# A change to a kernel

A Trainium2 kernel in raw Bass. Each change is traced through the code before it is run; then its result is given, and at the end why.

## The inputs

From the reference program:

~~~python
D_MODEL = 1024
BATCH = 1
SEQ = 512
DEPTH = 1
D_MIX = D_MODEL
EPS = 1e-6
ROPE_THETA = 10000.0
MLA_HEADS = 8
MLA_QK_NOPE = 64
MLA_QK_ROPE = 32
MLA_QK_DIM = MLA_QK_NOPE + MLA_QK_ROPE
MLA_V_DIM = 64
MLA_Q_RANK = 256
MLA_KV_RANK = 128
MLA_WIDTH = MLA_HEADS * MLA_V_DIM
ATTN_BLOCK = 128
RET_HEADS = 8
RET_HEAD_DIM = 64
RET_WIDTH = RET_HEADS * RET_HEAD_DIM
RET_CHUNK = 128
IN_SPLITS = (
    MLA_Q_RANK,
    MLA_KV_RANK,
    MLA_QK_ROPE,
    RET_WIDTH, RET_WIDTH, RET_WIDTH, RET_WIDTH,
)
IN_COLS = sum(IN_SPLITS)
PEER_HEADS = 8
PEER_N_KEYS = 128
PEER_N_EXPERTS = PEER_N_KEYS * PEER_N_KEYS
PEER_KEY_DIM = 256
PEER_HALF = PEER_KEY_DIM // 2
PEER_TOPK = 16
PEER_TOKEN_BLOCK = 128
D_MIX_2 = D_MODEL
DA_HEADS = 4
DA_HEAD_DIM = 64
DA_VAL_DIM = 2 * DA_HEAD_DIM
DA_QK = DA_HEADS * 2 * DA_HEAD_DIM
DA_WIDTH = DA_HEADS * DA_VAL_DIM
ML_HEADS = 4
ML_HEAD_DIM = (D_MIX_2 - DA_WIDTH) // ML_HEADS
ML_WIDTH = ML_HEADS * ML_HEAD_DIM
ML_CONV = 4
ML_CHUNK = 64
def setup_inputs(seed=0):
    out = dict(first_inputs(seed))
    for name, value in second_inputs(seed + 1).items():
        if name != "x":
            out[name + "_2"] = value
    return out
def setup_inputs(seed=0):
    import zlib
    import numpy as np
    out = dict(_drawn_inputs(seed))
    spreads = {}
    factors = {'g_q_norm': 4.183,
     'da_lambda_2': 3.204,
     'da_subln_g_2': 3.056,
     'ml_conv_b_2': 3.594,
     'ml_norm_g_2': 4.397,
     'norm_x_g_2': 7.05,
     'norm_mem_g_2': 7.979,
     'b_router_group_2': 53.416,
     'b_router_expert_2': 44.504,
     'norm_final_g_2': 7.564,
     'norm_ffn_g_2': 8.0}
    for name, (base, spread) in spreads.items():
        noise = np.random.default_rng([zlib.crc32(name.encode()), seed]).standard_normal(out[name].shape)
        drawn = base * np.exp(spread * noise) if base else spread * noise
        out[name] = jnp.asarray(drawn.astype(out[name].dtype))
    for name, factor in factors.items():
        out[name] = (out[name] * factor).astype(out[name].dtype)
    return out
~~~

## The kernel

This version passes the check below. Parts that the changes do not touch are left out, as marked.

~~~python
from contextlib import ExitStack, contextmanager
import numpy as np
import concourse.bass as bass
from concourse import mybir
F32 = mybir.dt.float32
F32R = mybir.dt.float32r
I32 = mybir.dt.int32
U32 = mybir.dt.uint32
ALU = mybir.AluOpType
ACT = mybir.ActivationFunctionType
AX_X = mybir.AxisListType.X
P = 128
T = 512
TT = T // P
D = 1024
# ... lines 16 to 19 left out
BANK = 512
# ... lines 21 to 30 left out
DA_H, DV_W = 4, 128
# ... lines 32 to 36 left out
NE = NG * EG
FE = 512
FC = FE // P
CAP = T
# ... lines 41 to 60 left out
def stage(nc, names):
    sems = {n: nc.alloc_semaphore(fresh(n)) for n in names.split()}
    if PAST:
        nc.clear_and_free_semaphores(list(PAST))
    PAST[:] = sems.values()
    with nc.Block() as block:
        yield block, sems
class Core:
    def __init__(self, nc, ctx, a):
        self.nc, self.a = nc, a
        self.bank = [ctx.enter_context(nc.psum_tensor(f"bank{i}", [P, BANK], F32)) for i in range(8)]
        def sb(name, shape, dt=F32):
            return ctx.enter_context(nc.sbuf_tensor(name, shape, dt))
# ... lines 74 to 85 left out
        self.ht = sb("ht", [P, DC, T])
# ... lines 87 to 89 left out
        self.rows_stored = nc.alloc_semaphore("rows_stored")
# ... lines 91 to 96 left out
        self.ring = [self.ring_ctx.enter_context(self.nc.sbuf_tensor(fresh("ring"), [P, DC, BANK], F32)) for _ in range(RING)]
        self.w_hi, self.w_lo = (self.ring_ctx.enter_context(self.nc.sbuf_tensor(fresh(n), [P, DC, BANK], F32R)) for n in ("w_hi", "w_lo"))
    def plan(self, w, c0, cols, groups=TT):
        rows = w.shape[0]
# ... lines 101 to 213 left out
def prelude(g, proj, ada_in, ada_acc, c_act, col, trig, ada_loaded, ada_used):
    nc, a = g.nc, g.a
    with ExitStack() as ctx:
        def sb(name, shape, dt=F32):
            return ctx.enter_context(nc.sbuf_tensor(name, shape, dt))
# ... lines 219 to 223 left out
        gain = sb("gain", [P, DC])
# ... lines 225 to 315 left out
def project(g, proj, ada_in, ada_acc, c_act, col, gate_row, trig, ada_loaded, ada_used):
    nc, a = g.nc, g.a
    pos_f, ang, turn, turn_i, over = trig
    units = [(c0, n) for c0, n in [(0, C_RQ)] + [(C_RQ + i * BANK, BANK) for i in range(4)]]
    with ExitStack() as ctx:
        bias = ctx.enter_context(nc.sbuf_tensor("bias2", [P, 16], F32))
        gain = ctx.enter_context(nc.sbuf_tensor("gain2", [P, DC], F32))
# ... lines 323 to 426 left out
def retention(g, proj):
# ... lines 428 to 430 left out
    with ExitStack() as ctx:
        def sb(name, shape, dt=F32):
            return ctx.enter_context(nc.sbuf_tensor(name, shape, dt))
# ... lines 434 to 437 left out
        gain = sb("ret_gain", [P, BANK])
# ... lines 439 to 529 left out
class Attention:
    def __init__(self, g, ctx, units, scale, s):
        self.g, self.units, self.scale, self.s = g, units, scale, s
        def sb(name, shape):
            return ctx.enter_context(g.nc.sbuf_tensor(fresh(name), shape, F32))
# ... lines 535 to 577 left out
    def dve(self, dve):
        g, s, units = self.g, self.s, self.units
        step = InOrder(dve, s["at_dve"])
# ... lines 581 to 595 left out
        def finish(u, inverted):
            v, out = units[u][4:]
            step.need(inverted)
            dve.wait_ge(s["at_summed"], u + 1)
            dve.tensor_scalar(out, g.bank[4 + u % 2][:, 0:v[0].shape[-1]], self.inv[:, u:u + 1], None, ALU.mult).then_inc(s["at_out"], 1)
# ... lines 601 to 631 left out
def latent_attention(g, proj):
# ... lines 633 to 638 left out
    with ExitStack() as ctx:
        def sb(name, shape, dt=F32):
            return ctx.enter_context(nc.sbuf_tensor(name, shape, dt))
# ... lines 642 to 644 left out
        with ExitStack() as early:
            def eb(name, shape, dt=F32):
                return early.enter_context(nc.sbuf_tensor(name, shape, dt))
# ... lines 648 to 762 left out
class NextNorm:
    SEMS = " f_gain f_sq f_root f_rs f_xn f_flipped f_act f_dve"
    def __init__(self, g, ctx, s, xn, summed, first_sum, bank0, scale=None, shift=None, gain_src=None):
        self.g, self.s, self.xn, self.summed, self.first_sum, self.bank0 = g, s, xn, summed, first_sum, bank0
        self.gain_src, self.shift = gain_src, shift
        def sb(name, shape):
            return ctx.enter_context(g.nc.sbuf_tensor(fresh(name), shape, F32))
# ... lines 770 to 920 left out
def norm_transposed(g, scale, shift, local, source=None, gain_src=None, keep=None, upto=0, tiles=TT, dst=None,
# ... lines 922 to 925 left out
    gain = None
    if gain_src is not None:
        gain = gain_keep if gain_keep is not None else local.enter_context(nc.sbuf_tensor(fresh("nt_gain"), [P, DC], F32))
# ... lines 929 to 1040 left out
class Memory:
    SEMS = " q_in q_sq q_root q_rs q_xn q_flipped q_out q_stored"
    FIRST_BANK, BANKS = 3, 5
    def __init__(self, g, ctx, s, first_unit, kt_out, v_out):
        self.g, self.s, self.first_unit, self.kt_out, self.v_out = g, s, first_unit, kt_out, v_out
        def sb(name, shape):
            return ctx.enter_context(g.nc.sbuf_tensor(name, shape, F32))
        MT = MEM // P
        self.rows = sb("mem_rows", [P, MT, D])
# ... lines 1050 to 1053 left out
        self.gain = sb("mem_gain", [P, DC])
# ... lines 1055 to 1117 left out
PICKS = PH * TOPK
# ... lines 1119 to 1134 left out
        for par in range(2):
# ... lines 1136 to 1150 left out
def choose_experts(g, top_v, top_i, key1_t, key2_t, gate_t, rows_at, rows_gate, first_unit, mem_kt, mem_v, early_gel):
    nc = g.nc
    with ExitStack() as ctx:
        def sb(name, shape, dt=F32):
            return ctx.enter_context(nc.sbuf_tensor(name, shape, dt))
# ... lines 1156 to 1268 left out
def spread_gates(g, key1_t, key2_t, gate_t, gates, early_gel):
# ... lines 1270 to 1273 left out
    with ExitStack() as ctx:
        def sb(name, shape, dt=F32):
            return ctx.enter_context(nc.sbuf_tensor(name, shape, dt))
# ... lines 1277 to 1339 left out
def experts(g, gates, early_gel, rows_at, rows_gate, acc):
# ... lines 1341 to 1356 left out
    with ExitStack() as ctx:
        def sb(name, shape, dt=F32):
            return ctx.enter_context(nc.sbuf_tensor(name, shape, dt))
# ... lines 1360 to 1375 left out
        with stage(nc, names + " j_zero j_hhi j_hlo j_uhi j_ulo j_vhi j_vlo j_a j_gelu j_w j_whi j_wlo j_o "
# ... lines 1377 to 1407 left out
            def _(pool):
                pool.memset(acc[:, :], 0.0).then_inc(s["j_zero"], 1)
                for n in range(2 * PICKS):
                    if n >= RINGS:
                        pool.wait_ge(s["j_used"], n - RINGS + 1)
                    table = a["u_rows"] if n < PICKS else a["expert_v"][0]
                    pool.indirect_dma_start(out=got[:, n % RINGS, :], out_offset=None, in_=table,
                                            in_offset=bass.IndirectOffsetOnAxis(ap=rows_at[:, n % PICKS:n % PICKS + 1], axis=0)
# ... lines 1416 to 1541 left out
def close_first(g, acc, gate):
    nc, a = g.nc, g.a
    with ExitStack() as ctx:
        gain = ctx.enter_context(nc.sbuf_tensor("final_gain", [P, D], F32))
# ... lines 1546 to 1576 left out
def project_second(g, tok, mv, conv, mi, mf, first_unit):
    nc, a = g.nc, g.a
    with ExitStack() as ctx:
        def sb(name, shape, dt=F32):
            return ctx.enter_context(nc.sbuf_tensor(name, shape, dt))
        raw = sb("conv_in", [P, 4, T])
# ... lines 1583 to 1585 left out
        with stage(nc, "l_par l_raw l_conv l_cdone l_tok l_small l_ones l_dve l_rot" + Products.SEMS) as (block, s):
# ... lines 1587 to 1610 left out
            def _(act):
# ... lines 1612 to 1614 left out
                for c in range(8):
# ... lines 1616 to 1620 left out
                    act.activation(raw[:, c % 4, :], g.bank[n % 6][:, :], ACT.Copy).then_inc(s["l_raw"], 1)
# ... lines 1622 to 1640 left out
            def _(dve):
                products.dve(dve)
                dve.wait_ge(s["l_par"], 48)
                for c in range(8):
                    dve.wait_ge(s["l_raw"], c + 1)
                    dve.tensor_scalar(conv[:, c, :], raw[:, c % 4, :], taps[:, 3, c:c + 1], cbias[:, c:c + 1], ALU.mult, ALU.add).then_inc(s["l_conv"], 1)
# ... lines 1647 to 1654 left out
                for half in range(4):
                    dve.wait_ge(s["l_tok"], 4 if half < 2 else 8)
                    v = tok[:, :, half * 256:(half + 1) * 256].rearrange("p i (h w) -> p i h w", w=RD)
                    rotate(dve, step, v[:, :, :, 0:HALF], v[:, :, :, HALF:RD], g.cos[:, 1].unsqueeze(2).to_broadcast(shape),
                           g.sin[:, 1].unsqueeze(2).to_broadcast(shape), tmp)
                dve.sem_inc(s["l_rot"], 1)
def differential(g, tok):
    nc, a = g.nc, g.a
    q, k, v, y = tok[:, :, 0:BANK], tok[:, :, BANK:2 * BANK], tok[:, :, 2 * BANK:3 * BANK], tok[:, :, 0:BANK]
    qt, kt = g.ht[:, 0:4, :], g.ht[:, 4:8, :]
# ... lines 1665 to 1667 left out
    with ExitStack() as ctx:
        def sb(name, shape, dt=F32):
            return ctx.enter_context(nc.sbuf_tensor(name, shape, dt))
# ... lines 1671 to 1677 left out
        gain = sb("subln", [P, DV_W])
        ms, rms, rs = (sb(n, [P, TT * DA_H]) for n in ("da_ms", "da_rms", "da_rs"))
        with stage(nc, "m_par m_dve m_lam m_lexp flipped flip_out m_s0 m_s1 m_max m_e0 m_e1 m_a m_t m_pt m_o m_y m_sq m_root m_gain") as (block, s):
            @block.sync
            def _(sp):
                sp.dma_start(lv[:, :, :], a["da_lambda_2"][0:1].rearrange("o j w -> o (j w)").partition_broadcast(P)).then_inc(s["m_par"], 16)
                sp.dma_start(gain[:, :], a["da_subln_g_2"][0:1, :].partition_broadcast(P)).then_inc(s["m_par"], 16)
# ... lines 1685 to 1724 left out
            def _(act):
                act.wait_ge(s["m_lam"], 1)
                act.activation(nlam[:, :], dots[:, :], ACT.Exp).then_inc(s["m_lexp"], 1)
                for n in range(8):
                    act.wait_ge(s["flipped"], n + 1)
                    act.activation(g.ht[:, n, :], g.bank[n % 4][:, :], ACT.Copy, scale=RD ** -0.5 if n < 4 else 1.0).then_inc(s["flip_out"], 1)
# ... lines 1731 to 1759 left out
            def _(dve):
# ... lines 1761 to 1806 left out
                step(dve.tensor_scalar(gain[:, :], gain[:, :], 1.0 - LAM0, None, ALU.mult))
                step(dve.tensor_tensor(yv, yv, rs[:, :].rearrange("p (i h) -> p i h", h=DA_H).unsqueeze(3).to_broadcast(whole), ALU.mult))
                step(dve.tensor_tensor(yv, yv, gain[:, :].unsqueeze(1).unsqueeze(1).to_broadcast(whole), ALU.mult))
def mlstm(g, tok, mv, conv, mi, mf):
# ... lines 1811 to 1813 left out
    with ExitStack() as ctx:
        def sb(name, shape, dt=F32):
            return ctx.enter_context(nc.sbuf_tensor(name, shape, dt))
# ... lines 1817 to 1823 left out
        gain = sb("ml_gain", [P, BANK])
        den, neg, mu, var, rms, rs = (sb(n, [P, TT, ML_H]) for n in ("ml_den", "ml_neg", "ml_mu", "ml_var", "ml_rms", "ml_rs"))
        ones_row, absf, ex, logs, cum, run = row
        with stage(nc, "n_par n_pool n_sel n_abs n_exp n_log n_dve n_u n_m n_em n_em2 n_t n_tc n_mb n_gap n_e n_diag n_s n_sd n_o n_y n_sq n_root n_gate") as (block, s):
            @block.sync
            def _(sp):
                sp.dma_start(gain[:, :], a["ml_norm_g_2"][0:1, :].partition_broadcast(P)).then_inc(s["n_par"], 16)
# ... lines 1831 to 1850 left out
            def _(dve):
# ... lines 1852 to 1879 left out
                step(dve.tensor_tensor(num, num, neg[:].unsqueeze(3).to_broadcast(whole), ALU.mult))
                step(dve.tensor_reduce(mu[:], num, AX_X, ALU.add))
                step(dve.tensor_scalar(mu[:], mu[:], 1.0 / ML_D, None, ALU.mult))
                step(dve.tensor_tensor(num, num, mu[:].unsqueeze(3).to_broadcast(whole), ALU.subtract))
# ... lines 1884 to 1888 left out
                step(dve.tensor_tensor(num, num, rs[:].unsqueeze(3).to_broadcast(whole), ALU.mult))
                dve.wait_ge(s["n_par"], 16)
                step(dve.tensor_tensor(num, num, gain[:, :].rearrange("p (h w) -> p h w", w=ML_D).unsqueeze(1).to_broadcast(whole), ALU.mult))
# ... lines 1892 to 1926 left out
            def _(pe):
# ... lines 1928 to 1932 left out
                def rows(h):
# ... lines 1934 to 1946 left out
                rows(0)
                rows(1)
                pe.wait_ge(s["n_tc"], 2)
                for h in range(ML_H):
# ... lines 1951 to 1955 left out
                    if h + 2 < ML_H:
                        rows(h + 2)
# ... lines 1958 to 1960 left out
def cross_attention(g, first_unit, mem_kt, mem_v, x_rows):
# ... lines 1962 to 1964 left out
    with ExitStack() as ctx:
        def sb(name, shape, dt=F32):
            return ctx.enter_context(nc.sbuf_tensor(name, shape, dt))
# ... lines 1968 to 1970 left out
        with ExitStack() as local, stage(nc, "p_out p_kv" + Products.SEMS) as (block, s):
# ... lines 1972 to 2000 left out
        with stage(nc, ATTN_SEMS) as (block, s):
# ... lines 2002 to 2011 left out
            @block.scalar
            def _(act):
                at.act(act)
        with ExitStack() as local:
            rows = qt[:, :, :].rearrange("p k t -> p (k t)").rearrange("p (i d) -> p i d", d=D)
            mix_out(g, lambda k: y[:, :, k * P:(k + 1) * P], first_unit + 2, None, local, rows, gain_src=a["norm_ffn_g_2"][0], store=x_rows)
# ... lines 2018 to 2024 stand in the diff
            return ctx.enter_context(nc.sbuf_tensor(name, shape, dt))
        logit = sb("logit", [P, TT, RG])
        gl = sb("group_logit", [P, TT, 8])
        g_top, e_top = sb("g_top", [P, TT, 8]), sb("e_top", [P, TT, 8])
        g_at, e_at = sb("g_at", [P, TT, 8], U32), sb("e_at", [P, TT, 8], U32)
        g_num, e_num = sb("g_num", [P, TT, 1]), sb("e_num", [P, TT, 2])
# ... lines 2031 to 2037 left out
        earlier = sb("e_earlier", [P, TT + 1, NE])
        before = sb("strictly_before", [P, P])
        prod = sb("e_prod", [P, 2, TT, NE])
        place = sb("e_place", [P, 2, TT])
        tag_i = sb("tag_i", [P, 2, TT], I32)
        tag = sb("tag", [P, 2, TT])
        tagged = sb("e_tagged", [P, 2, TT, NE])
        at_place = sb("at_place", [P, 2, TT, P])
# ... lines 2046 to 2069 stand in the diff
                flat = [v.rearrange("p i e -> p (i e)") for v in wide]
                pe.wait_ge(s["q_ready"], 1)
                pe.wait_ge(s["q_both"], 1)
                pe.matmul(g.bank[4][:, 0:TT * NE], before[:, :], flat[0], start=True, stop=False)
                pe.wait_ge(s["q_earlier"], 1)
                pe.matmul(g.bank[4][:, 0:TT * NE], g.ones[:, :], flat[1], start=False, stop=True).then_inc(s["q_pos"], 1)
                pe.matmul(g.bank[5][:, 0:NE], g.ones[:, :], earlier[:, TT, :], start=True, stop=True).then_inc(s["q_pos"], 1)
                pe.wait_ge(s["q_tagged"], 1)
                for c in range(2):
                    pe.wait_ge(s["q_place"], c + 1)
# ... lines 2080 to 2082 left out
                last.then_inc(s["q_list"], 1)
            @block.scalar
            def _(act):
                act.wait_ge(s["q_exp"], 1)
                act.activation(ex[:], ex[:], ACT.Exp).then_inc(s["q_exp"], 1)
                act.wait_ge(s["q_exp2"], 1)
                act.activation(ratio[:], ratio[:], ACT.Exp).then_inc(s["q_exp2"], 1)
            @block.vector
            def _(dve):
                step = InOrder(dve, s["q_dve"])
# ... lines 2093 to 2096 left out
                dve.wait_ge(s["q_low"], 1)
# ... lines 2098 to 2101 left out
                dve.tensor_tensor(ex[:], logit[:, :, 0:NG], g_top[:, :, 0:1].to_broadcast([P, TT, NG]), ALU.subtract).then_inc(s["q_exp"], 1)
                step(dve.tensor_copy(g_num[:], g_at[:, :, 0:1]))
                step(dve.tensor_tensor(pick[:], g.iota_p[:, 0:NG].unsqueeze(1).to_broadcast([P, TT, NG]), g_num[:].to_broadcast([P, TT, NG]), ALU.is_equal))
                step(dve.tensor_tensor(cross[:], logit[:, :, NG:RG].rearrange("p i (g e) -> p i e g", e=EG),
                                       pick[:].unsqueeze(2).to_broadcast([P, TT, EG, NG]), ALU.mult))
# ... lines 2107 to 2110 left out
                dve.tensor_tensor(ratio[:], e_top[:, :, 1:2], e_top[:, :, 0:1], ALU.subtract).then_inc(s["q_exp2"], 1)
                step(dve.tensor_copy(e_num[:], e_at[:, :, 0:2]))
                step(dve.scalar_tensor_tensor(e_num[:], g_num[:].to_broadcast([P, TT, 2]), float(EG), e_num[:], ALU.mult, ALU.add))
                for c in range(2):
                    step(dve.tensor_tensor(hit[:, c], g.iota_p[:, 0:NE].unsqueeze(1).to_broadcast([P, TT, NE]),
                                           e_num[:, :, c:c + 1].to_broadcast([P, TT, NE]), ALU.is_equal))
                dve.tensor_tensor(both[:], hit[:, 0], hit[:, 1], ALU.add).then_inc(s["q_both"], 1)
                dve.wait_ge(s["q_both"], 1)
                dve.wait_ge(s["q_ready"], 1)
# ... lines 2120 to 2123 left out
                last.then_inc(s["q_earlier"], 1)
                dve.wait_ge(s["q_tag"], 1)
                dve.tensor_tensor(tagged[:], hit[:], tag[:].unsqueeze(3).to_broadcast([P, 2, TT, NE]), ALU.mult).then_inc(s["q_tagged"], 1)
                dve.wait_ge(s["q_pos"], 1)
                step(dve.tensor_tensor(prod[:].rearrange("p c i e -> p c (i e)"), hit[:].rearrange("p c i e -> p c (i e)"),
                                       g.bank[4][:, 0:TT * NE].unsqueeze(1).to_broadcast([P, 2, TT * NE]), ALU.mult))
                step(dve.tensor_reduce(place[:], prod[:], AX_X, ALU.add))
                for c in range(2):
                    dve.tensor_tensor(at_place[:, c], g.iota_p[:, :].unsqueeze(1).to_broadcast([P, TT, P]),
                                      place[:, c, :].unsqueeze(2).to_broadcast([P, TT, P]), ALU.is_equal).then_inc(s["q_place"], 1)
                step(dve.scalar_tensor_tensor(slot[:, :, :], e_num[:].rearrange("p i c -> p c i"), float(CAP), place[:], ALU.mult, ALU.add))
                dve.wait_ge(s["q_pos"], 2)
                step(dve.tensor_reduce(most[:, :], g.bank[5][:, 0:NE], AX_X, ALU.max))
                step(dve.tensor_scalar(most[:, :], most[:, :], float(P), None, ALU.is_gt))
# ... lines 2138 to 2144 stand in the diff
                step(dve.tensor_scalar(one_plus[:], ratio[:], 1.0, None, ALU.add))
                step(dve.tensor_tensor(one_plus[:], one_plus[:], gw[:], ALU.mult))
                step(dve.reciprocal(weight[:, :, 0:1], one_plus[:]))
                step(dve.tensor_tensor(weight[:, :, 1:2], weight[:, :, 0:1], ratio[:], ALU.mult))
MOE_SEMS = (" r_w1_0 r_w1_1 r_w3_0 r_w3_1 r_w2_0 r_w2_1 r_x0 r_x1 r_st0 r_st1 r_paced r_idx r_xt r_xc r_h1 r_h3"
            " r_act r_z r_zt r_zc r_y r_yc r_zero r_go")
class Experts:
    def __init__(self, g, ctx, s, w13, w2, slots, x_rows, y_rows):
        self.g, self.s, self.w13, self.w2, self.slots = g, s, w13, w2, slots
        self.x_rows, self.y_rows = x_rows, y_rows
        def sb(name, shape, dt=F32):
            return ctx.enter_context(g.nc.sbuf_tensor(fresh(name), shape, dt))
        self.idx = sb("moe_idx", [P, 2], U32)
        self.rows = sb("moe_rows", [P, 2, D])
# ... lines 2159 to 2163 left out
    def load(self, sp, e, n, par, first):
        s, a = self.s, self.g.a
        if not first:
            sp.wait_ge(s["r_h1"], n - 1)
        sp.dma_start(self.w13[par][0][:, :, :], a["w1_2"][0][bass.ds(e, 1)].rearrange("o (p k) n -> p (o k) n", k=DC)).then_inc(s[f"r_w1_{par}"], 16)
        if not first:
            sp.wait_ge(s["r_h3"], n - 1)
        sp.dma_start(self.w13[par][1][:, :, :], a["w3_2"][0][bass.ds(e, 1)].rearrange("o (p k) n -> p (o k) n", k=DC)).then_inc(s[f"r_w3_{par}"], 16)
        if not first:
            sp.wait_ge(s["r_y"], 2 * (n - 1))
        sp.dma_start(self.w2[par][:, :].rearrange("p (k n) -> p k n", k=FC), a["w2_2"][0][bass.ds(e, 1)].rearrange("o (p k) n -> p (o k) n", k=FC)).then_inc(s[f"r_w2_{par}"], 16)
    def gather(self, pool, col, n, par, half, first):
        s = self.s
        if not first:
            pool.wait_ge(s[f"r_x{par}"], half * 16)
            pool.wait_ge(s["r_xt"], 2 * (n - 1))
        pool.tensor_copy(self.idx[:, par:par + 1], self.slots[:, bass.ds(col, 1)]).then_inc(s["r_idx"], 1)
        pool.wait_ge(s["r_idx"], n + 1)
        pool.sem_inc(s["r_paced"], 1)
        pool.indirect_dma_start(out=self.rows[:, par, :], out_offset=None, in_=self.x_rows,
                                in_offset=bass.IndirectOffsetOnAxis(ap=self.idx[:, par:par + 1], axis=0),
                                bounds_check=2 * T - 1, oob_is_err=False).then_inc(s[f"r_x{par}"], 16)
    def flip_rows(self, pe, n, par, half, first):
        s, g = self.s, self.g
        pe.wait_ge(s[f"r_x{par}"], (half + 1) * 16)
        for b in range(2):
            if not first:
                pe.wait_ge(s["r_xc"], 2 * (n - 1) + b + 1)
            for k in range(4):
                last = pe.transpose(g.bank[b][:, k * P:(k + 1) * P], self.rows[:, par, bass.ds(4 * b + k, P, step=DC)], g.ident[:, :])
            last.then_inc(s["r_xt"], 1)
    def up(self, pe, which, n, par, wait, first):
# ... lines 2196 to 2198 left out
        if not first:
            pe.wait_ge(s["r_act"] if which == 1 else s["r_z"], n)
        for k in range(DC):
            last = pe.matmul(g.bank[2 if which == 1 else 3][:, :], self.xt[:, par, k, :], self.w13[par][0 if which == 1 else 1][:, k, :],
                             start=(k == 0), stop=(k == DC - 1))
        last.then_inc(s[f"r_h{which}"], 1)
    def flip_z(self, pe, n, par, first):
        s, g = self.s, self.g
        pe.wait_ge(s["r_z"], n + 1)
        if not first:
            pe.wait_ge(s["r_zc"], n)
        for k in range(FC):
            last = pe.transpose(g.bank[4][:, k * P:(k + 1) * P], self.z[:, par, bass.ds(k, P, step=FC)], g.ident[:, :])
        last.then_inc(s["r_zt"], 1)
    def down(self, pe, n, par, wait, first):
# ... lines 2214 to 2216 left out
        for c in range(2):
            if not first:
                pe.wait_ge(s["r_yc"], 2 * (n - 1) + c + 1)
            for k in range(FC):
                last = pe.matmul(g.bank[5 + c][:, :], self.zt[:, par, k, :], self.w2[par][:, k * D + c * BANK:k * D + (c + 1) * BANK],
                                 start=(k == 0), stop=(k == FC - 1))
            last.then_inc(s["r_y"], 1)
    def act_front(self, act, n, par, early):
        s, g = self.s, self.g
        act.wait_ge(s["r_h1"], n + 1)
        if not early:
            act.wait_ge(s["r_z"], n - 1)
        act.activation(self.sil[:, par, :], g.bank[2][:, :], ACT.Silu).then_inc(s["r_act"], 1)
    def act_back(self, act, n, par, half, early):
        s, g = self.s, self.g
        act.wait_ge(s["r_zt"], n + 1)
        if not early:
            act.wait_ge(s["r_y"], 2 * (n - 1))
        act.activation(self.zt[:, par, :, :].rearrange("p k t -> p (k t)"), g.bank[4][:, :], ACT.Copy).then_inc(s["r_zc"], 1)
        if not early:
            act.wait_ge(s[f"r_st{par}"], half * 16)
        for c in range(2):
            act.wait_ge(s["r_y"], 2 * n + c + 1)
            act.activation(self.y[:, par, c * BANK:(c + 1) * BANK], g.bank[5 + c][:, :], ACT.Copy).then_inc(s["r_yc"], 1)
    def dve_rows(self, dve, n, par, early):
        s, g = self.s, self.g
        if not early:
            dve.wait_ge(s["r_h3"], n - 1)
        for b in range(2):
            dve.wait_ge(s["r_xt"], 2 * n + b + 1)
            dve.tensor_copy(self.xt[:, par, 4 * b:4 * b + 4, :], g.bank[b][:, :].rearrange("p (k t) -> p k t", t=P)).then_inc(s["r_xc"], 1)
    def dve_gate(self, dve, n, par, early):
        s, g = self.s, self.g
        dve.wait_ge(s["r_act"], n + 1)
        dve.wait_ge(s["r_h3"], n + 1)
        if not early:
            dve.wait_ge(s["r_zt"], n - 1)
        dve.tensor_tensor(self.z[:, par, :], g.bank[3][:, :], self.sil[:, par, :], ALU.mult).then_inc(s["r_z"], 1)
    def store(self, pool, n, par):
        s = self.s
        pool.wait_ge(s["r_yc"], 2 * n + 2)
        pool.sem_inc(s["r_paced"], 1)
        pool.indirect_dma_start(out=self.y_rows, out_offset=bass.IndirectOffsetOnAxis(ap=self.idx[:, par:par + 1], axis=0),
                                in_=self.y[:, par, :], in_offset=None,
                                bounds_check=2 * T - 1, oob_is_err=False).then_inc(s[f"r_st{par}"], 16)
def expert_loads():
    order = [(0, 0), (0, 1)]
# ... lines 2264 to 2269 left out
def raw_piece(raw, q):
    j = q % RAW_SLOTS
    return raw[j // PIECES][:, 2 * (j % PIECES):2 * (j % PIECES) + 2, :].rearrange("p k n -> p (k n)")
def load_piece(sp, a, raw, raw_in, q):
    n, kind = EXPERT_LOADS[q // PIECES]
    src = a[("w1_2", "w3_2", "w2_2")[kind]][0, n]
    k = FC if kind == 2 else DC
    at = k // PIECES * (q % PIECES)
# ... lines 2278 to 2284 stand in the diff
        def sb(name, shape, dt=F32):
            return ctx.enter_context(nc.sbuf_tensor(name, shape, dt))
        hi, lo = ([sb(f"ex_w_{n}{i}", [P, CH, D], F32R) for i in range(3)] for n in ("hi", "lo"))
        rows = g.ht[:, 0:4, :].rearrange("p (b k) t -> p b (k t)", b=2)
        y = g.ht[:, 4:8, :].rearrange("p (b k) t -> p b (k t)", b=2)
        xt_hi, xt_lo = sb("row_t_hi", [P, 2, DC, P], F32R), sb("row_t_lo", [P, 2, DC, P], F32R)
# ... lines 2291 to 2298 stand in the diff
            @block.sync
            def _(sp):
                for q in range(RAW_SLOTS, len(EXPERT_LOADS) * PIECES):
                    n, kind = EXPERT_LOADS[(q - RAW_SLOTS) // PIECES]
                    c = q % PIECES
                    if kind == 2:
                        sp.wait_ge(s["r_lo2"], n * CH + c + 1)
                    else:
                        sp.wait_ge(s["r_lo"], up_chunks(n, kind, c))
                    load_piece(sp, a, raw, raw_in, q)
                    if q == PIECES * EXPERT_LOADS.index((LIST_AT - 1, 0)):
                        sp.wait_ge(s["r_sent"], 16 * 2 * TT)
                        sp.dma_start(list_rows[:, :], table.rearrange("(r p) o -> r (p o)", p=P)).then_inc(s["r_rows"], 16)
            @block.gpsimd
            def _(pool):
# ... lines 2314 to 2329 stand in the diff
                pool.wait_ge(s["r_idf"], 1)
                for i in range(TT):
                    for c in range(2):
                        pool.indirect_dma_start(out=table, out_offset=bass.IndirectOffsetOnAxis(ap=slot[:, c, i:i + 1], axis=0),
                                                in_=pair[:, c, i:i + 1], in_offset=None).then_inc(s["r_sent"], 16)
                for n in range(NE):
                    if n + 3 < NE:
                        gather(n + 3)
# ... lines 2338 to 2349 stand in the diff
                        for k in range(4):
                            last = pe.transpose(g.bank[b][:, k * P:(k + 1) * P], rows[:, n % 2, bass.ds(4 * b + k, P, step=DC)], g.ident[:, :])
                        last.then_inc(s["r_xt"], 1)
                def up(n, which):
                    if which == 0:
                        pe.wait_ge(s["r_xlo"], 2 * n + 2)
                    if n:
                        pe.wait_ge(s["r_act" if which == 0 else "r_z"], n)
                    for k in range(DC):
                        if k % 2 == 0:
                            pe.wait_ge(s["r_lo"], up_chunks(n, which, k // 2))
# ... lines 2361 to 2365 left out
                def flip_z(n):
                    pe.wait_ge(s["r_z"], n + 1)
                    if n:
                        pe.wait_ge(s["r_zlo"], n)
                    for k in range(FC):
                        last = pe.transpose(g.bank[4][:, k * P:(k + 1) * P], z[:, bass.ds(k, P, step=FC)], g.ident[:, :])
                    last.then_inc(s["r_zt"], 1)
                def down(n):
                    pe.wait_ge(s["r_zlo"], n + 1)
                    if n:
                        pe.wait_ge(s["r_yc"], 2 * n)
                    for k in range(FC):
                        pe.wait_ge(s["r_lo2"], n * CH + k + 1)
# ... lines 2379 to 2382 left out
                        last.then_inc(s["r_y"], 1)
                flip_rows(0)
                for n in range(NE):
# ... lines 2386 to 2393 left out
                    if n == LIST_AT:
                        pe.wait_ge(s["r_rows"], 16)
                        pe.transpose(g.bank[7][:, 0:P], list_rows[:, :], g.ident[:, :]).then_inc(s["r_flip"], 1)
# ... lines 2397 to 2399 left out
            def _(act):
                def weights_hi(n, kind):
                    u = EXPERT_LOADS.index((n, kind))
                    for c in range(CH):
                        q = u * PIECES + c
                        act.wait_ge(raw_in[q % RAW_SLOTS], (q // RAW_SLOTS + 1) * 16)
                        if n:
                            act.wait_ge(s[used[kind]], (n - 1) * CH + c + 1)
                        act.activation(hi[kind][:, c, :], raw_piece(raw, u * PIECES + c), ACT.Copy).then_inc(s["r_hi"], 1)
                def rows_hi(n):
                    if n >= 2:
                        act.wait_ge(s["r_h3"], (n - 1) * CH)
                    for b in range(2):
                        act.wait_ge(s["r_xt"], 2 * n + b + 1)
                        act.activation(xt_hi[:, n % 2, 4 * b:4 * b + 4, :].rearrange("p k t -> p (k t)"), g.bank[b][:, :], ACT.Copy).then_inc(s["r_xhi"], 1)
                def z_hi(n):
                    act.wait_ge(s["r_zt"], n + 1)
                    if n:
                        act.wait_ge(s["r_y"], FC * n)
# ... lines 2419 to 2425 stand in the diff
                weights_hi(0, 0)
                rows_hi(0)
                weights_hi(0, 1)
                for n in range(NE):
                    act.wait_ge(s["r_h1"], CH * (n + 1))
                    if n:
                        act.wait_ge(s["r_zt"], n)
                    act.activation(z[:, :], g.bank[2][:, :], ACT.Silu).then_inc(s["r_act"], 1)
# ... lines 2434 to 2445 left out
            def _(dve):
                def weights_lo(n, which):
                    u = EXPERT_LOADS.index((n, which))
                    for c in range(CH):
                        dve.wait_ge(s["r_hi"], u * CH + c + 1)
                        dve.tensor_tensor(lo[which][:, c, :], raw_piece(raw, u * PIECES + c), hi[which][:, c, :].bitcast(F32), ALU.subtract).then_inc(s["r_lo"], 1)
                def down_low(n):
                    u = EXPERT_LOADS.index((n, 2))
                    for c in range(CH):
                        dve.wait_ge(s["r_hi"], u * CH + c + 1)
                        dve.tensor_tensor(lo[2][:, c, :], raw_piece(raw, u * PIECES + c), hi[2][:, c, :].bitcast(F32), ALU.subtract).then_inc(s["r_lo2"], 1)
                def rows_lo(n):
                    for b in range(2):
                        at = slice(4 * b, 4 * b + 4)
                        dve.wait_ge(s["r_xhi"], 2 * n + b + 1)
                        dve.tensor_tensor(xt_lo[:, n % 2, at, :].rearrange("p k t -> p (k t)"), g.bank[b][:, :],
                                          xt_hi[:, n % 2, at, :].rearrange("p k t -> p (k t)").bitcast(F32), ALU.subtract).then_inc(s["r_xlo"], 1)
                def z_lo(n):
                    dve.wait_ge(s["r_zhi"], n + 1)
                    dve.tensor_tensor(zt_lo[:, :, :].rearrange("p k t -> p (k t)"), g.bank[4][:, :],
                                      zt_hi[:, :, :].rearrange("p k t -> p (k t)").bitcast(F32), ALU.subtract).then_inc(s["r_zlo"], 1)
# ... lines 2467 to 2469 left out
                for n in range(NE):
# ... lines 2471 to 2475 left out
                    dve.wait_ge(s["r_act"], n + 1)
                    dve.wait_ge(s["r_h3"], CH * (n + 1))
                    dve.tensor_tensor(z[:, :], g.bank[3][:, :], z[:, :], ALU.mult).then_inc(s["r_z"], 1)
                    if n + 1 < NE:
                        weights_lo(n + 1, 1)
                    down_low(n)
                    if n == LIST_AT + 1:
# ... lines 2483 to 2489 stand in the diff
    with ExitStack() as ctx, stage(nc, MOE_SEMS) as (block, s):
        m = Experts(g, ctx, s, w13, w2, slots, x_rows, y_rows)
        def guarded(eng, body):
            flag = eng.value_load(over[0:1, 0:1], min_val=0, max_val=1)
            with eng.If(flag > 0):
                body(eng)
# ... lines 2496 to 2498 left out
        def blocks(eng, each):
            with eng.Fori(0, NE) as e:
                for r in range(MORE):
                    each(e, r, e * MORE + r, e * BLOCKS + r + 1)
        def load(sp):
            with sp.Fori(0, NE) as e:
# ... lines 2505 to 2510 stand in the diff
                m.store(pool, n, 0)
                pool.wait_ge(s["r_st0"], (n + 1) * 16)
                pool.sem_inc(s["r_go"], 1)
            blocks(pool, each)
        def products(pe):
            def each(e, r, n, col):
# ... lines 2517 to 2529 left out
            def each(e, r, n, col):
                m.dve_rows(dve, n, 0, True)
                m.dve_gate(dve, n, 0, True)
            blocks(dve, each)
        @block.sync
        def _(sp):
# ... lines 2536 to 2543 stand in the diff
            guarded(pe, products)
        @block.scalar
        def _(act):
            guarded(act, activations)
# ... lines 2548 to 2554 stand in the diff
            return ctx.enter_context(nc.sbuf_tensor(name, shape, dt))
        got = sb("got", [P, 2, TT, D])
        sq = sb("out_sq", [P, TT, D])
        res = sb("out_rows", [P, TT, D])
        gain = sb("out_gain", [P, D])
        ss, rms, rs = (sb(n, [P, TT]) for n in ("out_ss", "out_rms", "out_rs"))
# ... lines 2561 to 2571 stand in the diff
                    sp.dma_start(rows[:, i, :], res[:, i, :]).then_inc(s["t_stored"], 16)
                sp.wait_ge(s["t_stored"], 16 * TT)
            @block.vector
            def _(dve):
                for n in range(2 * TT):
                    i, c = n // 2, n % 2
                    dve.wait_ge(s[f"t_g{i}"], 32)
                    if n:
                        dve.wait_ge(s["t_add"], n)
                    dve.scalar_tensor_tensor(g.x[:, i, :], got[:, c, i, :], weight[:, i, c:c + 1], g.x[:, i, :], ALU.mult, ALU.add).then_inc(s["t_add"], 1)
                dve.wait_ge(s["t_gain"], 16)
                for i in range(TT):
                    dve.wait_ge(s["t_root"], i + 1)
                    dve.reciprocal(rs[:, i:i + 1], rms[:, i:i + 1]).then_inc(s["t_rs"], 1)
                    dve.wait_ge(s["t_rs"], i + 1)
                    dve.scalar_tensor_tensor(res[:, i, :], g.x[:, i, :], rs[:, i:i + 1], gain[:, :], ALU.mult, ALU.mult).then_inc(s["t_out"], 1)
            @block.scalar
            def _(act):
                for i in range(TT):
                    act.wait_ge(s["t_add"], 2 * i + 2)
                    act.activation(sq[:, i, :], g.x[:, i, :], ACT.Square, accum_out=ss[:, i:i + 1]).then_inc(s["t_sq"], 1)
                    act.wait_ge(s["t_sq"], i + 1)
                    act.activation(rms[:, i:i + 1], ss[:, i:i + 1], ACT.Sqrt, scale=1.0 / D, bias=g.eps[:, :]).then_inc(s["t_root"], 1)
def mixture(g, out, x_rows):
    nc, a = g.nc, g.a
    table = nc.dram_tensor("lists", (NE * CAP, 1), F32).ap()
    y_rows = nc.dram_tensor("moe_y_rows", (2 * T, D), F32).ap()
    g.ring_ctx.close()
    with ExitStack() as ctx:
        def sb(name, shape, dt=F32):
            return ctx.enter_context(nc.sbuf_tensor(name, shape, dt))
        slot = sb("slot", [P, 2, TT], U32)
        weight = sb("pair_weight", [P, TT, 2])
        slots, first_slots = sb("slots", [P, P], U32), sb("first_slots", [P, NE], U32)
# ... lines 2606 to 2619 stand in the diff
    for i in range(4):
        g.plan(a["w_in"][0], C_RQ + i * BANK, BANK)
    for i in range(2):
        g.plan(a["w_out"][0], i * BANK, BANK)
    for i in range(4):
        g.plan(a["w_query"][0], i * BANK, BANK)
# ... lines 2626 to 2636 left out
def second_mixer(g, first_unit):
# ... lines 2638 to 2640 left out
    with ExitStack() as ctx:
        def sb(name, shape, dt=F32):
            return ctx.enter_context(nc.sbuf_tensor(name, shape, dt))
# ... lines 2644 to 2658 left out
def build(nc, a):
    PAST.clear()
    NAMED.clear()
    with ExitStack() as ctx:
# ... lines 2663 to 2666 left out
        def sb(name, shape, dt=F32):
            return first.enter_context(nc.sbuf_tensor(name, shape, dt))
# ... lines 2669 to 2676 left out
        ada_loaded = [nc.alloc_semaphore(f"ada_loaded{i}") for i in range(ADA_SLOTS)]
        ada_used = nc.alloc_semaphore("ada_used")
        with ExitStack() as early:
# ... lines 2680 to 2682 left out
            trig = [early.enter_context(nc.sbuf_tensor(name, shape, dt)) for name, shape, dt in
                    (("pos_f", [P, 2, TT], F32), ("ang", angle, F32), ("turn", angle, F32), ("turn_i", angle, I32), ("over", angle, F32))]
# ... lines 2685 to 2711 left out
        x_rows = nc.dram_tensor("moe_x", (2 * T, D), F32).ap()
        cross_attention(g, 25, mem_kt, mem_v, x_rows)
        mixture(g, a["out"], x_rows)
# ... lines 2715 to 2733 left out
~~~

## The check

Each version is built for the chip and then run in the instruction-level simulator with its race detector on. The run must end, and the outputs must be finite and agree with the reference within bounds. A version can fail by a data race, a semaphore race, a deadlock, NaN or inf, wrong values, a read of memory that it has not written, or a refusal by the build. The simulator fills memory that was never written with NaN and refuses most reads of bytes that still belong to an earlier tile.

## Change 1, to the kernel above

~~~diff
--- before.py
+++ after.py
@@ -2018,7 +2018,12 @@
 RG = NG + NE
 ABSENT = float(1 << 20)
 RAW = 3
-def route(g, begin, table, slot, weight, first_slots, over):
+def gather_rows(pool, g, first_slots, x_rows, x_in, n):
+    rows = g.ht[:, 0:4, :].rearrange("p (b k) t -> p b (k t)", b=2)
+    pool.indirect_dma_start(out=rows[:, n % 2, :], out_offset=None, in_=x_rows,
+                            in_offset=bass.IndirectOffsetOnAxis(ap=first_slots[:, n:n + 1], axis=0),
+                            bounds_check=2 * T - 1, oob_is_err=False).then_inc(x_in[n % 2], 16)
+def route(g, begin, table, slot, weight, first_slots, over, x_rows, x_in):
     nc = g.nc
     with ExitStack() as ctx:
         def sb(name, shape, dt=F32):
@@ -2046,24 +2051,27 @@
         absent = sb("absent", [P, NE])
         zero = sb("zeros", [P, P])
         most = sb("most", [P, 1])
-        with stage(nc, "q_pool q_low q_ready q_tag q_zero q_dve q_exp q_exp2 q_both q_earlier q_pos q_tagged q_place q_list q_clear") as (block, s):
+        with stage(nc, "q_pool q_low q_ready q_tag q_zero q_dve q_exp q_exp2 q_both q_earlier q_pos q_tagged q_place q_list q_clear q_first") as (block, s):
             @block.sync
             def _(sp):
+                sp.wait_ge(s["q_zero"], 1)
+                sp.dma_start(table.rearrange("(r p) o -> r (p o)", p=P), zero[:, :]).then_inc(s["q_clear"], 16)
                 sp.wait_ge(g.rows_stored, 2 * TT * 16)
                 begin(sp)
-                sp.wait_ge(s["q_zero"], 1)
-                sp.dma_start(table.rearrange("(r p) o -> r (p o)", p=P), zero[:, :]).then_inc(s["q_clear"], 16)
                 sp.wait_ge(s["q_clear"], 16)
             @block.gpsimd
             def _(pool):
                 step = InOrder(pool, s["q_pool"])
                 pool.memset(gl[:, :, :], LOW).then_inc(s["q_low"], 1)
+                pool.memset(zero[:, :], ABSENT).then_inc(s["q_zero"], 1)
                 step(pool.iota(tag_i[:, :, :], pattern=[[T, 2], [P, TT]], base=1, channel_multiplier=1))
                 pool.tensor_copy(tag[:, :, :], tag_i[:, :, :]).then_inc(s["q_tag"], 1)
                 step(pool.memset(earlier[:, 0, :], 0.0))
                 pool.tensor_tensor(before[:, :], g.causal_t[:, :], g.ident[:, :], ALU.subtract).then_inc(s["q_ready"], 1)
-                pool.memset(zero[:, :], ABSENT).then_inc(s["q_zero"], 1)
                 step(pool.memset(g.ht[:, 0:4, :], 0.0))
+                pool.wait_ge(s["q_first"], 1)
+                for n in range(2):
+                    gather_rows(pool, g, first_slots, x_rows, x_in, n)
             @block.tensor
             def _(pe):
                 wide = [both[:, :, :], earlier[:, 0:TT, :]]
@@ -2138,7 +2146,7 @@
                 step(dve.tensor_copy(over[:, :], most[:, :]))
                 dve.wait_ge(s["q_list"], 1)
                 step(dve.tensor_scalar(absent[:, :], g.bank[6][:, 0:NE], 0.0, ABSENT, ALU.is_equal, ALU.mult))
-                step(dve.scalar_tensor_tensor(first_slots[:, :], g.bank[6][:, 0:NE], -1.0, absent[:, :], ALU.add, ALU.add))
+                dve.scalar_tensor_tensor(first_slots[:, :], g.bank[6][:, 0:NE], -1.0, absent[:, :], ALU.add, ALU.add).then_inc(s["q_first"], 1)
                 dve.wait_ge(s["q_exp"], 2)
                 step(dve.tensor_reduce(gw[:].rearrange("p i o -> p (i o)"), ex[:], AX_X, ALU.add))
                 dve.wait_ge(s["q_exp2"], 2)
@@ -2278,7 +2286,7 @@
     sp.dma_start(raw_piece(raw, q).rearrange("p (k n) -> p k n", k=k // PIECES),
                  src.rearrange("(p k) n -> p k n", k=k)[:, at:at + k // PIECES, :]).then_inc(raw_in[q % RAW_SLOTS], 16)
 LIST_AT = 8
-def run_experts(g, raw, raw_in, slots, first_slots, slot, table, x_rows, y_rows):
+def run_experts(g, raw, raw_in, slots, first_slots, slot, table, x_rows, y_rows, x_in, y_stored):
     nc, a = g.nc, g.a
     CH = DC // 2
     with ExitStack() as ctx:
@@ -2291,8 +2299,7 @@
         z = sb("ex_z", [P, FE])
         pair_i, pair, list_rows = sb("pair_i", [P, 2, TT], I32), sb("pair", [P, 2, TT]), sb("list_rows", [P, P])
         zt_hi, zt_lo = sb("ex_zt_hi", [P, FC, P], F32R), sb("ex_zt_lo", [P, FC, P], F32R)
-        names = " ".join(f"r_{n}{p}" for n in ("x", "st") for p in range(2))
-        with stage(nc, names + " r_id r_idf r_sent r_rows r_flip r_list r_xt r_xhi r_xlo r_hi r_lo r_h1 r_h3 r_act r_z r_zt r_zhi r_zlo r_lo2 r_y r_yc") as (block, s):
+        with stage(nc, "r_id r_idf r_sent r_rows r_flip r_list r_xt r_xhi r_xlo r_hi r_lo r_h1 r_h3 r_act r_z r_zt r_zhi r_zlo r_lo2 r_y r_yc") as (block, s):
             used = ("r_h1", "r_h3", "r_y")
             def up_chunks(n, which, c):
                 return (n * 2 + which) * CH + c + 1
@@ -2314,16 +2321,13 @@
                 def gather(n):
                     if n >= 2:
                         pool.wait_ge(s["r_xt"], 2 * (n - 1))
-                    pool.indirect_dma_start(out=rows[:, n % 2, :], out_offset=None, in_=x_rows,
-                                            in_offset=bass.IndirectOffsetOnAxis(ap=first_slots[:, n:n + 1], axis=0),
-                                            bounds_check=2 * T - 1, oob_is_err=False).then_inc(s[f"r_x{n % 2}"], 16)
+                    gather_rows(pool, g, first_slots, x_rows, x_in, n)
                 def scatter(n):
                     pool.wait_ge(s["r_yc"], 2 * n + 2)
                     pool.indirect_dma_start(out=y_rows, out_offset=bass.IndirectOffsetOnAxis(ap=first_slots[:, n:n + 1], axis=0),
                                             in_=y[:, n % 2, :], in_offset=None,
-                                            bounds_check=2 * T - 1, oob_is_err=False).then_inc(s[f"r_st{n % 2}"], 16)
-                for n in range(3):
-                    gather(n)
+                                            bounds_check=2 * T - 1, oob_is_err=False).then_inc(y_stored[n % 2], 16)
+                gather(2)
                 pool.iota(pair_i[:, :, :], pattern=[[T, 2], [P, TT]], base=0, channel_multiplier=1).then_inc(s["r_id"], 1)
                 pool.wait_ge(s["r_id"], 1)
                 pool.tensor_copy(pair[:, :, :], pair_i[:, :, :]).then_inc(s["r_idf"], 1)
@@ -2338,12 +2342,10 @@
                     if n:
                         scatter(n - 1)
                 scatter(NE - 1)
-                for par in range(2):
-                    pool.wait_ge(s[f"r_st{par}"], NE // 2 * 16)
             @block.tensor
             def _(pe):
                 def flip_rows(n):
-                    pe.wait_ge(s[f"r_x{n % 2}"], (n // 2 + 1) * 16)
+                    pe.wait_ge(x_in[n % 2], (n // 2 + 1) * 16)
                     for b in range(2):
                         if n:
                             pe.wait_ge(s["r_xlo"], 2 * (n - 1) + b + 1)
@@ -2419,7 +2421,7 @@
                     act.activation(zt_hi[:, :, :].rearrange("p k t -> p (k t)"), g.bank[4][:, :], ACT.Copy).then_inc(s["r_zhi"], 1)
                 def y_out(n):
                     if n >= 2:
-                        act.wait_ge(s[f"r_st{n % 2}"], n // 2 * 16)
+                        act.wait_ge(y_stored[n % 2], n // 2 * 16)
                     act.wait_ge(s["r_y"], FC * (n + 1))
                     for c in range(2):
                         act.activation(y[:, n % 2, c * BANK:(c + 1) * BANK], g.bank[5 + c][:, :], ACT.Copy).then_inc(s["r_yc"], 1)
@@ -2483,7 +2485,7 @@
                         dve.wait_ge(s["r_flip"], 1)
                         dve.tensor_copy(slots[:, :], g.bank[7][:, 0:P]).then_inc(s["r_list"], 1)
                 z_lo(NE - 1)
-def run_overflow(g, over, w13, w2, slots, x_rows, y_rows):
+def run_overflow(g, over, w13, w2, slots, x_rows, y_rows, y_stored):
     nc = g.nc
     BLOCKS = CAP // P
     MORE = BLOCKS - 1
@@ -2505,6 +2507,10 @@
                 sp.wait_ge(s["r_go"], e * MORE + 1)
                 m.load(sp, e, e, 0, True)
         def gather(pool):
+            for par in range(2):
+                pool.wait_ge(y_stored[par], NE // 2 * 16)
+            pool.memset(m.rows[:, :, :], 0.0).then_inc(s["r_zero"], 1)
+            pool.wait_ge(s["r_zero"], 1)
             pool.sem_inc(s["r_go"], 1)
             def each(e, r, n, col):
                 m.gather(pool, col, n, 0, n, True)
@@ -2536,8 +2542,6 @@
             guarded(sp, load)
         @block.gpsimd
         def _(pool):
-            pool.memset(m.rows[:, :, :], 0.0).then_inc(s["r_zero"], 1)
-            pool.wait_ge(s["r_zero"], 1)
             guarded(pool, gather)
         @block.tensor
         def _(pe):
@@ -2548,7 +2552,7 @@
         @block.vector
         def _(dve):
             guarded(dve, gates)
-def finish(g, weight, y_rows, out):
+def finish(g, weight, y_rows, out, y_stored):
     nc, a = g.nc, g.a
     with ExitStack() as ctx:
         def sb(name, shape, dt=F32):
@@ -2561,11 +2565,13 @@
         with stage(nc, "t_gain t_g0 t_g1 t_g2 t_g3 t_add t_sq t_root t_rs t_out t_stored") as (block, s):
             @block.sync
             def _(sp):
+                sp.dma_start(gain[:, :], a["norm_final_g_2"].unsqueeze(0).partition_broadcast(P)).then_inc(s["t_gain"], 16)
+                for par in range(2):
+                    sp.wait_ge(y_stored[par], NE // 2 * 16)
                 for i in range(TT):
                     for c in range(2):
                         row = c * T + i * P
                         sp.dma_start(got[:, c, i, :], y_rows[row:row + P, :]).then_inc(s[f"t_g{i}"], 16)
-                sp.dma_start(gain[:, :], a["norm_final_g_2"].unsqueeze(0).partition_broadcast(P)).then_inc(s["t_gain"], 16)
                 rows = out[0].rearrange("(i p) d -> p i d", p=P)
                 for i in range(TT):
                     sp.wait_ge(s["t_out"], i + 1)
@@ -2606,14 +2612,16 @@
         over = sb("over_flag", [P, 1], I32)
         raw = [sb(fresh("expert_raw"), [P, DC, BANK]) for _ in range(RAW)]
         raw_in = [nc.alloc_semaphore(f"raw_in{i}") for i in range(RAW_SLOTS)]
+        x_in = [nc.alloc_semaphore(f"expert_rows{i}") for i in range(2)]
+        y_stored = [nc.alloc_semaphore(f"expert_stored{i}") for i in range(2)]
         def begin(sp):
             for q in range(RAW_SLOTS):
                 load_piece(sp, a, raw, raw_in, q)
-        route(g, begin, table, slot, weight, first_slots, over)
+        route(g, begin, table, slot, weight, first_slots, over, x_rows, x_in)
         with ExitStack() as local:
-            run_experts(g, raw, raw_in, slots, first_slots, slot, table, x_rows, y_rows)
-            run_overflow(g, over, [raw[0:2]], [raw[2][:, :, :].rearrange("p k n -> p (k n)")], slots, x_rows, y_rows)
-        finish(g, weight, y_rows, out)
+            run_experts(g, raw, raw_in, slots, first_slots, slot, table, x_rows, y_rows, x_in, y_stored)
+            run_overflow(g, over, [raw[0:2]], [raw[2][:, :, :].rearrange("p k n -> p (k n)")], slots, x_rows, y_rows, y_stored)
+        finish(g, weight, y_rows, out, y_stored)
 def plan_weights(g):
     a = g.a
     g.plan(a["w_in"][0], 0, C_RQ)
~~~

### Trace

1. Hunks in order.
 - `gather_rows` is new. It gathers `x_rows` (DRAM) into `g.ht[:, 0:4, :]` through `first_slots` and increments `x_in[n % 2]`.
 - `route` sync: the clear of `table` (from `zero`, on `q_clear`) moves ahead of `sp.wait_ge(g.rows_stored, 2 * TT * 16)`.
 - `route` gpsimd: the `zero` memset moves up. After the `g.ht` memset come a wait on `q_first` and gathers 0 and 1.
 - `route` vector: the `first_slots` write increments `q_first` instead of going through `step`.
 - `run_experts`: `r_x*` becomes `x_in`, `r_st*` becomes `y_stored`. Only `gather(2)` remains up front, and the closing waits on the scatters go.
 - `run_overflow`: the `y_stored` waits and the `m.rows` memset move inside the guarded body.
 - `finish`: the gain load comes first, then the `y_stored` waits, then the reads of `y_rows`.
 - `mixture`: four semaphores are allocated and passed on.

2. Table clear and `zero`. Pool runs `pool.memset(zero[:, :], ABSENT).then_inc(s["q_zero"], 1)`, and SP waits for `q_zero` 1 before its DMA. SP still ends with `sp.wait_ge(s["q_clear"], 16)`, so the clear has landed before the stage closes and before `run_experts` scatters into `table`. The clear no longer waits for `rows_stored`, but it touches neither `x_rows` nor the `raw` slots. The raw loads in `begin(sp)` still follow the `rows_stored` wait. This closes.

3. `q_first` and its count. The vector engine writes `absent` under `step`, then `first_slots` with `.then_inc(s["q_first"], 1)`. One increment meets one `pool.wait_ge(s["q_first"], 1)`. Could dropping `step` leave a later vector read unordered? The next printed lines use `ex`, `ratio` and `gw`, not `first_slots`. The index bytes are complete before the gather reads them. `first_slots` has the same name, shape `[P, NE]` and U32 dtype that the old gather used, so the operands stay legal.

4. Destination of the early gathers. `step(pool.memset(g.ht[:, 0:4, :], 0.0))` precedes them. `InOrder` is in left-out lines. The same queue has `step(pool.iota(tag_i...))` followed by a bare `tensor_copy` reading `tag_i`, which would need `step` to wait for its own instruction. On that reading the zeros have landed before either DMA writes. The rows skipped for `ABSENT` then hold zero. The gathers use halves 0 and 1 of `rows`, and the printed `route` instructions have no other access to `g.ht`.

5. Source of the early gathers. Who writes `x_rows`, and what orders those writes before gathers 0 and 1?
 - `cross_attention` calls `mix_out(..., store=x_rows)`. The interior of `mix_out` is left out.
 - `g.rows_stored` is allocated in `Core`, outside any `stage`, so it outlives the stage that issues the stores. `route` asks it for 2 * 4 * 16 = 128, which is eight DMA completions. `x_rows` has 2 * T = 1024 rows, that is eight tiles of 128.
 - Before the change, SP held that wait inside `route`, and the first gather came in the next stage, after the block closed. The SP wait therefore covered it.
 - After the change, Pool waits only on `q_first` and on its own steps. `gather_rows` contains no wait.

6. Could `q_first` carry the order indirectly? It is raised by the vector engine after `q_list`. `q_list` comes from TensorE after `q_ready`, `q_both`, `q_earlier`, `q_tagged` and `q_place`. Those are raised by Pool and the vector engine. SP raises only `q_clear` and, through `begin`, `raw_in`. No printed wait in `route` outside SP names either one. After the change the clear is issued before SP's `rows_stored` wait.
 A few vector and TensorE lines of `route` are left out, so an unseen wait on `rows_stored` is not excluded. The changed Pool block is printed whole and has none.

7. Could the queues order it? The stores belong to an earlier stage, and the gathers are issued by Pool. The Trainium skill's DMA page says that nothing orders DMAs across the sixteen engines, that even one queue does not order a read after an earlier write, and that a dependent DMA must be issued after a wait on the first one's semaphore. A long routing computation in between is time, not order. Unless the stage boundary itself retires the stores, gather 0 (`n = 0`, `x_in[0]`) reads DRAM rows whose writes nothing on Pool's path has waited for. If the boundary did retire them, the separate long-lived semaphore and SP's wait would serve little purpose. Finding: an unordered DRAM write and read on `x_rows`.

8. `x_in` across the stages. These semaphores are not in `PAST`, so `clear_and_free_semaphores` does not touch them, the same arrangement as `raw_in`. `flip_rows(0)` waits `x_in[0] >= 16`, `flip_rows(1)` waits `x_in[1] >= 16`, and `flip_rows(2)` waits `x_in[0] >= 32`. `gather(2)` waits `r_xt >= 2`, which comes after `flip_rows(0)` has met 16, so two gathers of one parity are never in flight on one count. In the loop, `n = 0` issues `gather(3)`, and the last gather is `NE - 1`. Nothing is doubled or missed.

9. `y_stored`. `scatter(n)` waits `r_yc >= 2n + 2`. ScalarE waits `y_stored[n % 2] >= n // 2 * 16` before it rewrites that half of `y`: at `n = 2` the value is 16, at `n = 4` it is 32. Each parity ends at `NE // 2 * 16`. The last scatters read `g.ht[:, 4:8, :]` and `first_slots`. The first belongs to `Core`, the second to `mixture`, and neither is freed there.

10. Overflow. When the flag is set, Pool waits for both `y_stored` totals, clears `m.rows` and waits `r_zero`, all before `r_go` and the first gather. When the flag is clear, no printed line reads `m.rows`. The later stores in `y_rows` each end with `pool.wait_ge(s["r_st0"], (n + 1) * 16)`. Both paths close.

11. `finish`. SP waits for both `y_stored` totals before any `got` load, so the expert rows in `y_rows` have landed. The gain load writes its own tile, and the vector engine still waits `t_gain` 16. This closes.

12. Forecast. Deadlock looks unlikely, since every new wait has a producer that does not depend on it. Space is unchanged because no tile is added. The one open access is the gather of `x_rows` inside `route`: its stores are guarded by `rows_stored`, and only SP waits on that. No printed line joins SP's wait to Pool before the block ends, so the first failure expected is a DRAM data race. The remaining doubt is an unseen wait in `mix_out` or in the left-out lines of `route`.

Verdict before the run: it fails with a data race (chance of passing: 25 in 100).

### Result

The version failed with a data race.

~~~text
RaceCondition: Single-core race (core 0)
READ(moe_x) without proper synchronization with prior op WRITE(moe_x) that updates rows_stored to 16, but this READ only waited on rows_stored >= 0. Both are SDMA packets (numbered per (queue, engine) ring, over the whole run, in the order their producers registered them): prior is packets on HWDGE queue of SP (qSPDynamicHW) engines 0,1,2,3,4,5,6,7,8,9,10,11,12,13,14,15 (#792 on engine 0); current is packet #259 on SWDGE queue 0 (qPoolDynamic) engine 0: different DMA queues, and nothing but a waited semaphore orders packets across queues. Remedy: wait the earlier DMA's semaphore before issuing [cut]
Prior Instruction I-16550 :  SP DMACopy wait:S[e_gained_3]>=1 out=[dt.float32@moe_x_set:[[1024, 128], [1, 1024]]] in=[dt.float32@x_qt_set:[[4096, 128], [1, 1024]]] queue=qSPDynamicHW mode=Copy oob_is_err=True cce_op=AluOpType.bypass single_packet=False ant_dge_precooked=True  update:S[rows_stored]+=16
Current Instruction I-17149 :  PL DMACopy out=[dt.float32@ht_set:[[4096, 128], [1, 1024]]] in=[dt.float32@moe_x_set:[[1024, 1024], [1, 1024]], dt.uint32@first_slots_set:[[32, 128], [1, 1]], R[Pool_val_1023_17147]] queue=qPoolDynamic mode=Copy oob_is_err=False cce_op=AluOpType.bypass single_packet=False ant_dge_precooked=False  update:S[expert_rows0]+=16
~~~

## Why change 1 failed

Another version passed the same check. Against the failing version:

~~~diff
--- before.py
+++ after.py
@@ -2069,6 +2069,7 @@
                 step(pool.memset(earlier[:, 0, :], 0.0))
                 pool.tensor_tensor(before[:, :], g.causal_t[:, :], g.ident[:, :], ALU.subtract).then_inc(s["q_ready"], 1)
                 step(pool.memset(g.ht[:, 0:4, :], 0.0))
+                pool.wait_ge(g.rows_stored, 2 * TT * 16)
                 pool.wait_ge(s["q_first"], 1)
                 for n in range(2):
                     gather_rows(pool, g, first_slots, x_rows, x_in, n)
~~~

`gather_rows(pool, g, first_slots, x_rows, x_in, n)` now runs inside `route`, on Pool. Pool's only waits before it there are its own `step` calls and `pool.wait_ge(s["q_first"], 1)`.

The rows come from SP copies that each add 16 to `rows_stored`. The message names one that takes it to 16 (I-16550), and the gather I-17149, which had waited for `rows_stored >= 0`. All eight stores make 2 * 4 * 16 = 128.

Only SP waits for 128, and no printed wait carries that to Pool inside the block. `q_first` comes from the vector engine. In the kernel before the change, every gather of `x_rows` stood in `run_experts` or `run_overflow`, after the block that holds SP's wait, so that block's end protected them.

The repair adds `pool.wait_ge(g.rows_stored, 2 * TT * 16)` before the gathers. It cures the fault: the full count means that all the stores have landed before Pool issues the read.

A chip is exposed too (not run there). The Trainium skill's DMA page says nothing orders DMAs across engines, and that a dependent DMA must be issued after a wait on the first one's semaphore. A late store would give the gather stale rows, although the long routing work makes that unlikely in time. The deciding rule stands in both that page and the message.

The trace in hindsight. The cause is the one reported. Step 5 decided it: only SP waits for `rows_stored`, and `gather_rows` has no wait; steps 6 and 7 closed the indirect routes through `q_first` and the queues. Recounted: 128 is eight stores of 16, and 1024 rows are eight tiles of 128.

The result settles the doubt about an unseen wait in `mix_out` or the left-out `route` lines: none reached Pool, as `rows_stored >= 0` shows. It also settles that the earlier stage's boundary did not retire the stores. Step 4 inferred `InOrder`, which is in left-out lines. The passing version keeps the rest, which agrees with steps 8 to 11 in the simulator only.

To carry over. When a DMA read moves from a later block into the block where another engine waits for the stores it depends on, check that the issuing engine itself waits for the stores' full semaphore count, directly or through a semaphore raised after that wait.
